# A change to a kernel

A Trainium2 kernel in Tile. Each change is traced through the code before it is run; then its result is given, and at the end why.

## The inputs

From the reference program:

~~~python
D_MODEL = 1024
BATCH = 1
SEQ = 256
DEPTH = 2
HEAD_DIM = 64
N_MIXERS = 2
DSW_GROUPS = ((128, 1), (512, 4), (2048, 16))
DSW_N_GROUPS = len(DSW_GROUPS)
DSW_HEADS_PER_GROUP = D_MODEL // (2 * HEAD_DIM)
DSW_HEADS = DSW_N_GROUPS * DSW_HEADS_PER_GROUP
DSW_OUT_WIDTH = DSW_HEADS_PER_GROUP * HEAD_DIM
MOBA_HEADS = D_MODEL // HEAD_DIM
MOBA_BLOCK = 256
MOBA_TOPK = 3
MOBA_Q_CHUNK = 32
D_FF = 4 * D_MODEL
REL_BUCKETS = 32
REL_MAX_DISTANCE = 2048
BIAS_HEADS = max(DSW_HEADS, MOBA_HEADS)
N_A_LAYERS = (DEPTH + 1) // 2
N_B_LAYERS = DEPTH // 2
EPS = 1e-6
NEG = -1e30
SCALE = HEAD_DIM ** -0.5
kernel_name = "hybrid_dilated_moba_sqrelu"
_drawn_inputs = setup_inputs
def setup_inputs(seed: int = 0) -> dict:
    key = jax.random.key(seed)
    ks = jax.random.split(key, 16)
    D = D_MODEL
    nrm = lambda k, shape, s: jax.random.normal(k, shape, jnp.float32) * s
    a_qkv_cols = 3 * DSW_HEADS * HEAD_DIM
    b_qkv_cols = 3 * MOBA_HEADS * HEAD_DIM
    return {
        "x": nrm(ks[0], (BATCH, SEQ, D), 1.0),
        "rel_bias": nrm(ks[1], (REL_BUCKETS, BIAS_HEADS), 0.3),
        "norm_mix": 1.0 + nrm(ks[2], (DEPTH, D), 0.02),
        "norm_ffn": 1.0 + nrm(ks[3], (DEPTH, D), 0.02),
        "a_w_qkv": nrm(ks[4], (N_A_LAYERS, D, a_qkv_cols), D ** -0.5),
        "a_q_gain": 1.0 + nrm(ks[5], (N_A_LAYERS, HEAD_DIM), 0.02),
        "a_k_gain": 1.0 + nrm(ks[6], (N_A_LAYERS, HEAD_DIM), 0.02),
        "a_w_o": nrm(ks[7], (N_A_LAYERS, DSW_OUT_WIDTH, D), DSW_OUT_WIDTH ** -0.5),
        "b_w_qkv": nrm(ks[8], (N_B_LAYERS, D, b_qkv_cols), D ** -0.5),
        "b_q_gain": 1.0 + nrm(ks[9], (N_B_LAYERS, HEAD_DIM), 0.02),
        "b_k_gain": 1.0 + nrm(ks[10], (N_B_LAYERS, HEAD_DIM), 0.02),
        "b_w_o": nrm(ks[11], (N_B_LAYERS, MOBA_HEADS * HEAD_DIM, D), (MOBA_HEADS * HEAD_DIM) ** -0.5),
        "ffn_w1": nrm(ks[12], (DEPTH, D, D_FF), D ** -0.5),
        "ffn_w2": nrm(ks[13], (DEPTH, D_FF, D), 0.5 * D_FF ** -0.5),
    }
def setup_inputs(seed=0):
    import zlib
    import numpy as np
    out = dict(_drawn_inputs(seed))
    spreads = {}
    factors = {'norm_mix': 5.769,
     'norm_ffn': 3.67,
     'a_q_gain': 8.0,
     'a_k_gain': 8.0,
     'b_q_gain': 8.0,
     'b_k_gain': 8.0}
    for name, (base, spread) in spreads.items():
        noise = np.random.default_rng([zlib.crc32(name.encode()), seed]).standard_normal(out[name].shape)
        drawn = base * np.exp(spread * noise) if base else spread * noise
        out[name] = __import__('jax').numpy.asarray(drawn.astype(out[name].dtype))
    for name, factor in factors.items():
        out[name] = (out[name] * factor).astype(out[name].dtype)
    return out
~~~

## The kernel

This version passes the check below.

~~~python
import math
from contextlib import ExitStack
import numpy as np
import concourse.bass as bass
import concourse.tile as tile
from concourse import mybir
from concourse.masks import make_identity
from concourse._compat import with_exitstack
F32 = mybir.dt.float32
F32R = mybir.dt.float32r
AF = mybir.ActivationFunctionType
ALU = mybir.AluOpType
AX = mybir.AxisListType
P = 128
S = 256
NT = 2
D = 1024
HD = 64
DFF = 4096
REL_BUCKETS = 32
REL_MAX_DISTANCE = 2048
GROUPS = ((128, 1), (512, 4), (2048, 16))
NG = 3
HG = 8
HB = 16
EPS = 1e-6
NEG = -1e30
NV = 512
RAW = 5
SPLIT = 7
NPT = 10
def _constants():
    dist = 255 - np.arange(NV)
    n = np.maximum(dist, 0)
    half = REL_BUCKETS // 2
    large = half + (np.log(np.maximum(n, 1) / half) / math.log(REL_MAX_DISTANCE / half) * half).astype(np.int64)
    bucket = np.where(n < half, n, np.minimum(large, REL_BUCKETS - 1))
    onehot = (np.arange(REL_BUCKETS)[:, None] == bucket[None, :]).astype(np.float32)
    mask_a = np.zeros((NG * HG, NV), np.float32)
    for g, (window, dil) in enumerate(GROUPS):
        ok = (dist >= 0) & (dist <= window) & (dist % dil == 0)
        mask_a[g * HG:(g + 1) * HG] = np.where(ok, 0.0, NEG)[None, :]
    mask_b = np.broadcast_to(np.where(dist >= 0, 0.0, NEG)[None, :], (HB, NV)).astype(np.float32)
    return onehot, mask_a, mask_b
@with_exitstack
def trunk(ctx, tc, x, rel_bias, norm_mix, norm_ffn, a_w_qkv, a_q_gain, a_k_gain, a_w_o,
          b_w_qkv, b_q_gain, b_k_gain, b_w_o, ffn_w1, ffn_w2, onehot, mask_a, mask_b, out):
    nc = tc.nc
    const = ctx.enter_context(tc.tile_pool(name="const", bufs=1))
    wp = ctx.enter_context(tc.tile_pool(name="wp", bufs=1))
    act = ctx.enter_context(tc.tile_pool(name="act", bufs=1))
    small = ctx.enter_context(tc.tile_pool(name="small", bufs=6))
    dram = ctx.enter_context(tc.tile_pool(name="dram", bufs=1, space=bass.MemoryType.DRAM))
    ps = ctx.enter_context(tc.tile_pool(name="ps", bufs=1, space=bass.MemoryType.PSUM))
    ctx.enter_context(tc.manual_schedule())
    def bank(tag, name):
        return ps.tile([P, 512], F32, tag=tag, bufs=2, name=name)
    def work(tag, bufs, name):
        return act.tile([P, 512], F32, tag=tag, bufs=bufs, name=name)
    units, index = [], {}
    def plan(key, src, rows, gain=None):
        for k in range(rows // 256):
            index[key, k] = len(units)
            units.append((src[k * 256:(k + 1) * 256], None if gain is None else gain + 2 * k))
    order_a = [[(w, g, hf) for w, g in two] for hf in range(2)
               for two in ((("q", 0), ("q", 1)), (("q", 2), ("k", 0)), (("k", 1), ("k", 2)))]
    order_a += [[("v", 0, 0), ("v", 1, 0)], [("v", 2, 0), ("v", 2, 1)], [("v", 0, 1), ("v", 1, 1)]]
    order_b = [[(w, c, 0), (w, c, 1)] for w, c in (("q", 0), ("k", 0), ("q", 1), ("k", 1), ("v", 0), ("v", 1))]
    def plan_qkv(layer, w, order, n, gain):
        for i, ((what, g, hf), (what2, g2, hf2)) in enumerate(order):
            c0 = ("qkv".index(what) * n + g) * 512 + hf * 256
            step = ("qkv".index(what2) * n + g2) * 512 + hf2 * 256 - c0
            src = w[:, c0:c0 + 512] if step == 256 else \
                w[:, c0 - hf * 256:c0 - hf * 256 + 2 * step].rearrange("k (a n) -> k a n", n=step)[:, :, hf * 256:hf * 256 + 256]
            plan((layer, i), src, D, gain)
    def plan_ffn(i):
        def up(j):
            plan(("up", i, j), ffn_w1[i][:, j * 512:(j + 1) * 512], D, 16 + 8 * i)
        up(0)
        for j in range(8):
            if j < 7:
                up(j + 1)
            for n in range(2):
                plan(("down", i, j, n), ffn_w2[i][j * 512:(j + 1) * 512, n * 512:(n + 1) * 512], 512)
    plan_qkv("a", a_w_qkv[0], order_a, NG, 0)
    for n in range(2):
        plan(("wo", "a", n, 0), a_w_o[0][:, n * 512:(n + 1) * 512], 512)
    plan_ffn(0)
    plan_qkv("b", b_w_qkv[0], order_b, 2, 8)
    for hc in range(2):
        for n in range(2):
            plan(("wo", "b", n, hc), b_w_o[0][hc * 512:(hc + 1) * 512, n * 512:(n + 1) * 512], 512)
    plan_ffn(1)
    raw, split = {}, {}
    done = set()
    st = {"dma": 0, "hi": 0, "lo": 0, "asked": 0, "first": 0, "beat": 0, "seq": 0}
    later = []
    def next_dma():
        i = st["dma"]
        if i >= len(units):
            return
        raw[i] = wp.tile([P, 2, 512], F32, tag="raw", bufs=RAW, name=f"raw_{i}")
        src = units[i][0]
        if len(src.shape) == 2:
            src, dst = src.rearrange("(c p) n -> p c n", p=P), raw[i]
        else:
            src, dst = src.rearrange("(c p) a n -> p c a n", p=P), raw[i].rearrange("p c (a n) -> p c a n", a=2)
        if i < 4 or len(src.shape) == 4:
            for c in range(2):
                nc.sync.dma_start(dst[:, c], src[:, c])
        else:
            nc.sync.dma_start(dst, src)
        st["dma"] += 1
    def parts(s):
        i, c = divmod(s, 2)
        return raw[i][:, c, :], split[i][0][:, c, :], split[i][1][:, c, :], units[i][1]
    def next_hi():
        i, c = divmod(st["hi"], 2)
        if i >= len(units) or i >= st["first"] + SPLIT:
            return False
        if c == 0:
            split[i] = (wp.tile([P, 2, 512], F32R, tag="hi", bufs=SPLIT, name=f"hi_{i}"),
                        wp.tile([P, 2, 512], F32R, tag="lo", bufs=SPLIT, name=f"lo_{i}"))
        w, hi, _, gain = parts(st["hi"])
        if gain is None:
            nc.scalar.activation(hi, w, AF.Copy)
        else:
            nc.scalar.activation(hi, w, AF.Copy, scale=gt[:, gain + c:gain + c + 1])
        st["hi"] += 1
        return True
    def next_lo():
        c = st["lo"] % 2
        w, hi, lo, gain = parts(st["lo"])
        if gain is None:
            nc.vector.tensor_sub(lo, w, hi.bitcast(F32))
        else:
            nc.vector.scalar_tensor_tensor(lo, w, gt[:, gain + c:gain + c + 1], hi.bitcast(F32),
                                           op0=ALU.mult, op1=ALU.subtract)
        st["lo"] += 1
        if c == 1:
            next_dma()
    def next_slice():
        more = next_hi()
        if st["lo"] < st["hi"] - (1 if more else 0):
            next_lo()
    def weight(key, k):
        i = index[key, k // 2]
        s = 2 * i + k % 2
        st["asked"] = max(st["asked"], s + 1)
        while st["hi"] <= s:
            assert next_hi(), (key, k)
        while st["lo"] <= s:
            next_lo()
        return split[i][0][:, k % 2, :], split[i][1][:, k % 2, :]
    def used(key, k):
        done.add(index[key, k // 2])
        while st["first"] in done:
            st["first"] += 1
    def defer(beats, fn):
        st["seq"] += 1
        later.append((st["beat"] + beats, st["seq"], fn))
    def beat(n=1):
        for _ in range(n):
            st["beat"] += 1
            while True:
                due = sorted(e for e in later if e[0] <= st["beat"])
                if not due:
                    break
                later.remove(due[0])
                due[0][2]()
            if st["beat"] % 2 == 0 or st["lo"] < st["asked"] + 4:
                next_slice()
    def flush():
        while later:
            e = min(later)
            later.remove(e)
            e[2]()
    def mm3(acc, a, b, first, last):
        nc.tensor.matmul(acc, lhsT=a[0], rhs=b[0], start=first, stop=False)
        nc.tensor.matmul(acc, lhsT=a[0], rhs=b[1], start=False, stop=False)
        nc.tensor.matmul(acc, lhsT=a[1], rhs=b[0], start=False, stop=last)
    h = const.tile([P, NT, D], F32, name="h")
    xv = x[0].rearrange("(p t) d -> p t d", t=NT)
    gst = const.tile([36, P], F32, name="gst")
    nc.scalar.dma_start(gst[0:16, :], norm_mix.rearrange("l (c p) -> (l c) p", p=P))
    nc.sync.dma_start(h[:, 0, 0:512], xv[:, 0, 0:512])
    nc.sync.dma_start(h[:, 1, 0:512], xv[:, 1, 0:512])
    for _ in range(2):
        next_dma()
    nc.sync.dma_start(h[:, :, 512:], xv[:, :, 512:])
    for _ in range(RAW - 2):
        next_dma()
    idle = work("z", 4, "idle")[:, 0:P]
    nc.vector.memset(idle, 0.0)
    warm_ps = bank("o", "warm_ps")
    def keep_warm(n):
        for _ in range(n):
            nc.tensor.matmul(warm_ps[:, 0:P], lhsT=idle, rhs=idle, start=True, stop=True)
    ident = const.tile([P, P], F32, name="ident")
    make_identity(nc, ident)
    rev = const.tile([P, P], F32, name="rev")
    nc.gpsimd.memset(rev, 0.0)
    nc.gpsimd.affine_select(out=rev, in_=rev, compare_op=ALU.not_equal, fill=1.0, base=-(P - 1),
                            pattern=[[1, P]], channel_multiplier=1)
    spread = const.tile([P, S + 1], F32, name="spread")
    nc.gpsimd.memset(spread, 0.0)
    nc.gpsimd.affine_select(out=spread, in_=spread, compare_op=ALU.not_equal, fill=1.0, base=1,
                            pattern=[[-1, S + 1]], channel_multiplier=2)
    mhalf = const.tile([P, 16], F32, name="mhalf")
    nc.gpsimd.memset(mhalf, -0.5)
    warm = const.tile([P, 1], F32, name="warm")
    nc.scalar.activation(warm, ident[:, 0:1], AF.Exp)
    gt = const.tile([P, 36], F32, name="gt")
    gqk = {}
    def gains(r0, r1, name):
        gps = bank("tp", f"gps_{name}")
        nc.tensor.transpose(out=gps[:, r0:r1], in_=gst[r0:r1, :], identity=ident[r0:r1, r0:r1])
        nc.vector.tensor_copy(gt[:, r0:r1], gps[:, r0:r1])
    keep_warm(6)
    gains(0, 16, "mix")
    def other_gains():
        rest = const.tile([20, P], F32, name="rest")
        nc.sync.dma_start(rest[0:16, :], norm_ffn.rearrange("l (c p) -> (l c) p", p=P))
        for i, g in enumerate((a_q_gain, a_k_gain, b_q_gain, b_k_gain)):
            src = bass.AP(tensor=g.tensor, offset=g.offset, ap=[[HD, 1], [0, 2], [1, HD]])
            nc.sync.dma_start(rest[16 + i:17 + i, :].rearrange("o (j d) -> o j d", j=2), src)
        def turned():
            gps = bank("tp", "gps_rest")
            nc.tensor.transpose(out=gps[:, 0:20], in_=rest, identity=ident[0:20, 0:20])
            nc.vector.tensor_copy(gt[:, 16:36], gps[:, 0:20])
            for i, layer in enumerate("ab"):
                gqk[layer] = const.tile([P, 1], F32, name=f"gqk_{layer}")
                nc.vector.scalar_tensor_tensor(gqk[layer], gt[:, 32 + 2 * i:33 + 2 * i], HD ** -0.5,
                                               gt[:, 33 + 2 * i:34 + 2 * i], op0=ALU.mult, op1=ALU.mult)
        defer(6, turned)
    vdram_a = dram.tile([NG * HG, 2, NV // 2], F32, name="vdram_a")
    vdram_b = dram.tile([HB, NV], F32, name="vdram_b")
    def bias_vectors():
        rel = const.tile([REL_BUCKETS, NG * HG], F32, name="rel")
        oh = work("pT", NPT, "oh")[:REL_BUCKETS]
        nc.sync.dma_start(rel, rel_bias)
        nc.sync.dma_start(oh, onehot)
        for layer, n, mask, dst in (("a", NG * HG, mask_a, vdram_a), ("b", HB, mask_b, vdram_b)):
            mv = work("pT", NPT, f"mv_{layer}")
            nc.sync.dma_start(mv[:n], mask)
            def vectors(layer=layer, n=n, dst=dst, mv=mv):
                vps = bank("tp", f"vps_{layer}")
                nc.tensor.matmul(vps[:n], lhsT=rel[:, :n], rhs=oh, start=True, stop=True)
                vec = work("pT", NPT, f"vec_{layer}")
                if layer == "a":
                    nc.vector.tensor_add(vec[:n].rearrange("r (b a) -> r a b", b=2),
                                         vps[:n].rearrange("r (a b) -> r a b", b=2),
                                         mv[:n].rearrange("r (a b) -> r a b", b=2))
                    nc.sync.dma_start(dst.rearrange("r b a -> r (b a)"), vec[:n])
                else:
                    nc.vector.tensor_add(vec[:n], vps[:n], mv[:n])
                    nc.sync.dma_start(dst, vec[:n])
            defer(8 if layer == "a" else 12, vectors)
    def load_bias(layer, p):
        b = act.tile([P, 2, 640], F32, tag="bias", bufs=2, name=f"bias_{layer}_{p}")
        if layer == "a":
            for blk, (g, y, off) in enumerate(((0, 0, 0), (0, 1, 0), (1, 1, 0), (2, 1, 0), (0, 0, 1))):
                src = bass.AP(tensor=vdram_a.tensor, offset=vdram_a.offset + ((g * HG + 2 * p) * 2 + y) * 256 + off,
                              ap=[[1, P], [512, 2], [1, P]])
                nc.sync.dma_start(b[:, :, blk * P:(blk + 1) * P], src)
        else:
            for c0, n, y in ((0, S, 0), (S, P, P)):
                src = bass.AP(tensor=vdram_b.tensor, offset=vdram_b.offset + 2 * p * NV + y,
                              ap=[[1, P], [NV, 2], [1, n]])
                nc.sync.dma_start(b[:, :, c0:c0 + n], src)
        return b
    u = {}
    rstd = {}
    def norm_transpose(which, half, t, natural):
        if t == 0:
            u[half] = tuple(act.tile([P, 4, S], F32R, tag=f"u{half}{s}", bufs=1, name=f"u{s}_{which}_{half}")
                            for s in ("h", "l"))
        tp = bank("tp", f"ut_{which}_{half}_{t}")
        for c in range(4):
            k = 4 * half + c
            nc.tensor.transpose(out=tp[:, c * P:(c + 1) * P], in_=h[:, t, k * P:(k + 1) * P], identity=ident)
        hi, lo = u[half]
        i = tp.rearrange("p (c q) -> p c q", c=4)
        if natural:
            hi, lo = (z.rearrange("p c (q t) -> p t c q", t=NT)[:, t] for z in (hi, lo))
        else:
            hi, lo = (z[:, :, t * P:(t + 1) * P] for z in (hi, lo))
        nc.scalar.activation(hi, i, AF.Copy)
        nc.vector.tensor_sub(lo, i, hi.bitcast(F32))
    def norm_scale(which, natural):
        ss = small.tile([P, NT], F32, tag="ss", name=f"ss_{which}")
        for t in range(NT):
            sq = act.tile([P, D], F32, tag="junk", bufs=1, name=f"sq_{which}_{t}")
            nc.scalar.activation(sq, h[:, t, :], AF.Square, accum_out=ss[:, t:t + 1])
        if natural:
            sp = bank("tp", f"ssn_{which}")
            for t in range(NT):
                for b in range(2):
                    c0 = P * t + 1 - b
                    nc.tensor.matmul(sp[:, t:t + 1], lhsT=spread[:, c0:c0 + P], rhs=ss[:, b:b + 1],
                                     start=b == 0, stop=b == 1)
            ss = sp[:, 0:NT]
        ms = small.tile([P, NT], F32, tag="ms", name=f"ms_{which}")
        nc.vector.tensor_scalar(ms, ss, 1.0 / D, EPS, op0=ALU.mult, op1=ALU.add)
        r = small.tile([P, NT], F32, tag="rstd", name=f"rstd_{which}")
        if which % 2:
            nc.vector.reciprocal(r, ms)
        else:
            nc.gpsimd.tensor_tensor(r, ms, mhalf[:, 0:NT], op=ALU.pow)
        for t in range(NT):
            rstd[t] = r[:, t:t + 1]
    def norm_half(which, half, natural=False, lead=2):
        for t in range(NT):
            defer(lead + t, lambda t=t: norm_transpose(which, half, t, natural))
        if half == 1:
            defer(lead + 4, lambda: norm_scale(which, natural))
    def ux(k, cols):
        hi, lo = u[k // 4]
        return hi[:, k % 4, cols], lo[:, k % 4, cols]
    V, T, oT = {}, {}, {}
    def project(layer, order):
        ng = NG if layer == "a" else 2
        for what in "qk":
            T[what] = act.tile([P, ng, 4, S], F32, tag=f"{what}T", bufs=1, name=f"{what}T_{layer}")
        for g in range(ng):
            V[g] = act.tile([P, NT, 512], F32, tag="v", bufs=3, name=f"v_{layer}{g}")
        for n, pieces in enumerate(order):
            key = (layer, n)
            nm = f"{layer}{n}"
            acc = {}
            passes = [(0, range(4)), (1, range(4)), (0, range(4, 8)), (1, range(4, 8))] if n == 0 else \
                [(0, range(8)), (1, range(8))]
            norms = pieces[0][0] != "v"
            if norms:
                rs = act.tile([P, NT, 8], F32, tag="rs", bufs=3, name=f"rs_{nm}")
            zs = {}
            for t, ks in passes:
                if t not in acc:
                    acc[t] = bank("acc", f"acc_{nm}_{t}")
                for k in ks:
                    mm3(acc[t], ux(k, slice(t * P, (t + 1) * P)), weight(key, k), k == 0, k == 7)
                    if t == 1 and k % 2:
                        used(key, k)
                    beat()
                if ks[-1] != 7:
                    continue
                if not norms:
                    def values(t=t, acc=acc, pieces=pieces):
                        for i, (_, g, hf) in enumerate(pieces):
                            nc.scalar.activation(V[g][:, t, hf * S:(hf + 1) * S], acc[t][:, i * S:(i + 1) * S],
                                                 AF.Copy, scale=rstd[t])
                    defer(1, values)
                    continue
                def raw_heads(t=t, acc=acc, nm=nm, zs=zs, rs=rs):
                    z = zs[t] = work("z", 4, f"z_{nm}_{t}")
                    nc.scalar.activation(z, acc[t], AF.Copy, scale=rstd[t])
                    sq = act.tile([P, D], F32, tag="junk", bufs=1, name=f"hsq_{nm}_{t}")[:, :512]
                    nc.scalar.activation(sq, z, AF.Square)
                    defer(2, lambda: nc.vector.tensor_reduce(
                        rs[:, t, :], sq.rearrange("p (h d) -> p h d", d=HD), op=ALU.add, axis=AX.X))
                defer(1, raw_heads)
            if norms:
                head_norm(layer, pieces, nm, rs, zs)
    def head_norm(layer, pieces, nm, rs, zs):
        box = {}
        def scale():
            nc.vector.tensor_scalar(rs, rs, 1.0 / HD, EPS, op0=ALU.mult, op1=ALU.add)
            r = box["r"] = act.tile([P, NT, 8], F32, tag="r", bufs=3, name=f"r_{nm}")
            nc.gpsimd.tensor_tensor(r, rs, mhalf.rearrange("p (a b) -> p a b", a=NT), op=ALU.pow)
        def normed(t):
            z = zs[t].rearrange("p (h d) -> p h d", d=HD)
            nc.vector.tensor_tensor(z, z, box["r"][:, t, :].unsqueeze(2).to_broadcast([P, 8, HD]), op=ALU.mult)
        def turned(t):
            tp = bank("tp", f"t_{nm}_{t}")
            for i in range(4):
                nc.tensor.transpose(out=tp[:, i * P:(i + 1) * P], in_=zs[t][:, i * P:(i + 1) * P],
                                    identity=rev if pieces[i // 2][0] == "q" else ident)
            def keep():
                for i, (what, g, hf) in enumerate(pieces):
                    o = T[what][:, g, 2 * hf:2 * hf + 2, t * P:(t + 1) * P]
                    p = tp[:, i * S:(i + 1) * S].rearrange("p (a q) -> p a q", a=2)
                    if what == "k":
                        nc.vector.tensor_copy(o, p)
                    else:
                        nc.scalar.activation(o, p, AF.Copy, scale=gqk[layer])
            defer(1, keep)
        defer(4, scale)
        for t in range(NT):
            defer(10 + t, lambda t=t: normed(t))
            defer(12 + t, lambda t=t: turned(t))
    def attend(layer):
        npair = 4 if layer == "a" else 8
        steps = [(p, a, t) for p in range(npair) for a in range(2) for t in range(NT)] if layer == "a" else \
            [(p, a, None) for p in range(npair) for a in range(2)]
        nst = len(steps) // npair
        bias, probs, turned, o, den, ob = {}, {}, {}, {}, {}, {}
        def blocks(a, t):
            if layer == "b":
                return [(1, None, 0), (1, None, 1), (0, None, 0)]
            own = [(t, g, t) for g in range(NG)]
            return own + [(0, 0, 1)] if t == 0 else [(1, 0, 0)] + own
        def logits(n):
            p, a, t = steps[n]
            sp = bank("s", f"s_{layer}_{n}")
            L = work("L", 3, f"L_{layer}_{n}")
            bl = blocks(a, t)
            w = len(bl) * P
            rows = slice(a * HD, (a + 1) * HD)
            for i, (qt, g, kt) in enumerate(bl):
                c, pr = (g, p) if layer == "a" else (p // 4, p % 4)
                nc.tensor.matmul(sp[:, i * P:(i + 1) * P], lhsT=T["q"][rows, c, pr, qt * P:(qt + 1) * P],
                                 rhs=T["k"][rows, c, pr, kt * P:(kt + 1) * P], start=True, stop=True)
            if n % nst == 0:
                den[p] = small.tile([P, NT, 2], F32, tag="den", name=f"den_{layer}_{p}")
                o[p] = bank("o", f"o_{layer}_{p}")
            nmax = small.tile([P, NT], F32, tag="nmax", name=f"nmax_{layer}_{n}")
            off = P if layer == "a" and t == 0 else 0
            rows_of = []
            for qt in range(NT):
                mine = [i for i in range(len(bl)) if bl[i][0] == qt]
                if mine:
                    rows_of.append((qt, L[:, mine[0] * P:(mine[-1] + 1) * P]))
            def biased():
                nc.vector.tensor_add(L[:, :w], sp[:, :w], bias[p][:, a, off:off + w])
                for qt, lv in rows_of:
                    nc.vector.tensor_reduce(nmax[:, qt:qt + 1], lv, op=ALU.max, axis=AX.X, negate=True)
                if n % nst == nst - 1 and p + 2 < npair:
                    bias[p + 2] = load_bias(layer, p + 2)
            def exps():
                for qt, lv in rows_of:
                    nc.scalar.activation(lv, lv, AF.Exp, bias=nmax[:, qt:qt + 1], accum_out=den[p][:, qt, a:a + 1])
            defer(1, biased)
            defer(3, exps)
            probs[n] = L
        def turn(n):
            p, a, t = steps[n]
            w = len(blocks(a, t)) * P
            tp = bank("tp", f"pt_{layer}_{n}")
            for i in range(w // P):
                nc.tensor.transpose(out=tp[:, i * P:(i + 1) * P], in_=probs[n][:, i * P:(i + 1) * P], identity=ident)
            pT = turned[n] = work("pT", NPT, f"pT_{layer}_{n}")
            def keep():
                if layer == "b" and n % 2:
                    nc.vector.tensor_copy(pT[:, :w], tp[:, :w])
                else:
                    nc.scalar.activation(pT[:, :w], tp[:, :w], AF.Copy)
            defer(1, keep)
        def weigh(n):
            p, a, t = steps[n]
            bl = blocks(a, t)
            for i, (qt, g, kt) in enumerate(bl):
                v = V[g if layer == "a" else p // 4]
                col = ((p % 4) * 2 + a) * HD
                nc.tensor.matmul(o[p][:, (qt * 2 + a) * HD:(qt * 2 + a + 1) * HD], lhsT=turned[n][:, i * P:(i + 1) * P],
                                 rhs=v[:, kt, col:col + HD], start=i == 0 or bl[i - 1][0] != qt,
                                 stop=i == len(bl) - 1 or bl[i + 1][0] != qt)
            if n % nst == nst - 1:
                rd = small.tile([P, 4], F32, tag="rd", name=f"rd_{layer}_{p}")
                nc.vector.reciprocal(rd, den[p].rearrange("p t i -> p (t i)"))
                z = ob[p] = act.tile([P, S], F32, tag="ob", bufs=2, name=f"ob_{layer}_{p}")
                nc.vector.tensor_tensor(z.rearrange("p (a d) -> p a d", d=HD),
                                        o[p][:, 0:S].rearrange("p (a d) -> p a d", d=HD),
                                        rd.unsqueeze(2).to_broadcast([P, 4, HD]), op=ALU.mult)
        def finish(p):
            if p % 4 == 0:
                oT[p // 4] = tuple(act.tile([P, 4, S], F32R, tag="ol", bufs=4, name=f"o{s}_{layer}_{p}") for s in "hl")
            tp = bank("tp", f"ot_{layer}_{p}")
            for t in range(NT):
                nc.tensor.transpose(out=tp[:, t * P:(t + 1) * P], in_=ob[p][:, t * P:(t + 1) * P], identity=rev)
            hi, lo = (z[:, p % 4, :] for z in oT[p // 4])
            i = tp[:, 0:S]
            if layer == "b":
                hi, lo = (z.rearrange("p (b t q) -> p t q b", b=2, t=2) for z in (hi, lo))
                i = i.rearrange("p (t q b) -> p t q b", t=2, b=2)
            nc.scalar.activation(hi, i, AF.Copy)
            nc.vector.tensor_sub(lo, i, hi.bitcast(F32))
        def first_bias():
            for p in range(2):
                bias[p] = load_bias(layer, p)
        return first_bias, logits, turn, weigh, finish
    def wo_group(layer, n, acc, hc, ks, nhc):
        for k in ks:
            key = ("wo", layer, n, hc)
            for t in range(NT):
                q = slice(t * P, (t + 1) * P)
                hi, lo = oT[hc]
                mm3(acc[t], (hi[:, k, q], lo[:, k, q]), weight(key, k),
                    hc == 0 and k == 0, hc == nhc - 1 and k == 3)
                if t == 1 and k % 2:
                    used(key, k)
                beat()
    def add_half(n, acc, scale=None):
        for t in range(NT):
            hs = h[:, t, n * 512:(n + 1) * 512]
            if scale is None:
                nc.vector.tensor_add(hs, acc[t], hs)
            else:
                nc.vector.scalar_tensor_tensor(hs, acc[t], scale[t], hs, op0=ALU.mult, op1=ALU.add)
    def ffn(i, after):
        hid, y = {}, {}
        def up(j):
            key = ("up", i, j)
            hh, hl = hid[j] = tuple(act.tile([P, 4, S], F32R, tag="ol", bufs=4, name=f"h{s}_{i}_{j}") for s in "hl")
            first = j == 0
            banks = {}
            def relu2(b, c0, n):
                w = n * S
                r = work("z", 4, f"r_{i}_{j}_{b}")[:, :w]
                defer(1, lambda: nc.scalar.activation(r, banks[b][:, :w], AF.Relu))
                ho, lo = (z[:, c0:c0 + n, :].rearrange("p c q -> p (c q)") for z in (hh, hl))
                defer(3, lambda: nc.vector.tensor_mul(r, r, r))
                defer(5, lambda: nc.scalar.activation(ho, r, AF.Copy))
                defer(7, lambda: nc.vector.tensor_sub(lo, r, ho.bitcast(F32)))
            for c, ks in [(c, r) for r in (range(4), range(4, 8)) for c in range(4)] if first else \
                    [(c, range(8)) for c in range(4)]:
                b, off = (c, 0) if first else (c // 2, c % 2 * S)
                if b not in banks:
                    banks[b] = bank("acc" if b < 2 else "o", f"up_{i}_{j}_{b}")
                o = banks[b][:, off:off + S]
                for k in ks:
                    whi, wlo = weight(key, k)
                    uh, ul = ux(k, slice(0, S))
                    cols = slice(c * P, (c + 1) * P)
                    nc.tensor.matmul(o, lhsT=whi[:, cols], rhs=uh, start=k == 0, stop=False)
                    nc.tensor.matmul(o, lhsT=whi[:, cols], rhs=ul, start=False, stop=False)
                    nc.tensor.matmul(o, lhsT=wlo[:, cols], rhs=uh, start=False, stop=k == 7)
                    if c == 3 and k % 2:
                        used(key, k)
                    if k % 2:
                        beat()
                if ks[-1] == 7 and first:
                    relu2(b, c, 1)
                elif ks[-1] == 7 and c % 2:
                    relu2(b, c - 1, 2)
        def down(j):
            hh, hl = hid[j]
            for n in range(2):
                key = ("down", i, j, n)
                if j == 0:
                    y[n] = [bank("so"[n], f"y_{i}_{n}_{t}") for t in range(NT)]
                for k in range(4):
                    for t in range(NT):
                        q = slice(t * P, (t + 1) * P)
                        mm3(y[n][t], (hh[:, k, q], hl[:, k, q]), weight(key, k), j == 0 and k == 0, j == 7 and k == 3)
                        if t == 1 and k % 2:
                            used(key, k)
                        beat()
                if j == 7:
                    after(n, y[n])
        up(0)
        for j in range(8):
            if j < 7:
                up(j + 1)
            down(j)
    for t in range(NT):
        norm_transpose(0, 0, t, False)
        keep_warm(1)
    keep_warm(2)
    for t in range(NT):
        defer(4 + t, lambda t=t: norm_transpose(0, 1, t, False))
    defer(9, lambda: norm_scale(0, False))
    defer(12, other_gains)
    defer(14, bias_vectors)
    def place(layer, logit_at, turn_at, weigh_at):
        first_bias, logits, turn, weigh, finish = attend(layer)
        nst = 4 if layer == "a" else 2
        defer(30 if layer == "a" else 2, first_bias)
        for n in range(16):
            defer(logit_at(n), lambda n=n: logits(n))
            defer(turn_at(n), lambda n=n: turn(n))
            defer(weigh_at(n), lambda n=n: weigh(n))
            if n % nst == nst - 1:
                defer(weigh_at(n) + 2, lambda n=n: finish(n // nst))
    place("a", lambda n: 64 + 7 * n if n < 8 else 113 + 4 * (n - 8),
          lambda n: 70 + 7 * n if n < 8 else 118 + 4 * (n - 8),
          lambda n: 130 + 2 * n if n < 8 else 146 + 3 * (n - 8) // 4)
    project("a", order_a)
    acc = {0: [bank("acc", f"wo_a_0_{t}") for t in range(NT)]}
    wo_group("a", 0, acc[0], 0, [0, 1], 1)
    acc[1] = [bank("s", f"wo_a_1_{t}") for t in range(NT)]
    wo_group("a", 1, acc[1], 0, [0, 1], 1)
    wo_group("a", 0, acc[0], 0, [2], 1)
    wo_group("a", 0, acc[0], 0, [3], 1)
    add_half(0, acc[0])
    norm_half(1, 0, lead=1)
    wo_group("a", 1, acc[1], 0, [2, 3], 1)
    add_half(1, acc[1])
    norm_half(1, 1)
    def to_second(n, y):
        add_half(n, y, rstd)
        norm_half(2, n, natural=True, lead=3 if n == 0 else 2)
    ffn(0, to_second)
    place("b", lambda n: 48 + 4 * n if n < 8 else 80 + 3 * (n - 8),
          lambda n: 53 + 4 * n if n < 8 else 84 + 3 * (n - 8),
          lambda n: 82 + 2 * n if n < 8 else max(98 + n - 8, 86 + 3 * (n - 8)))
    project("b", order_b)
    acc = {0: [bank("acc", f"wo_b_0_{t}") for t in range(NT)]}
    wo_group("b", 0, acc[0], 0, range(4), 2)
    acc[1] = [bank("s", f"wo_b_1_{t}") for t in range(NT)]
    wo_group("b", 1, acc[1], 0, range(4), 2)
    wo_group("b", 0, acc[0], 1, range(4), 2)
    add_half(0, acc[0])
    norm_half(3, 0, lead=3)
    wo_group("b", 1, acc[1], 1, range(4), 2)
    add_half(1, acc[1])
    norm_half(3, 1)
    ov = out[0].rearrange("(p t) d -> p t d", t=NT)
    def to_out(n, y):
        for t in range(NT):
            hs = h[:, t, n * 512:(n + 1) * 512]
            nc.vector.scalar_tensor_tensor(hs, y[t], rstd[t], hs, op0=ALU.mult, op1=ALU.add)
            nc.sync.dma_start(ov[:, t, n * 512:(n + 1) * 512], hs)
    ffn(1, to_out)
    flush()
_INS = ["x", "rel_bias", "norm_mix", "norm_ffn", "a_w_qkv", "a_q_gain", "a_k_gain", "a_w_o",
        "b_w_qkv", "b_q_gain", "b_k_gain", "b_w_o", "ffn_w1", "ffn_w2"]
def kernel(**inputs):
    import concourse.bacc as _bacc
    from concourse.bass_utils import run_bass_kernel_spmd as _run
    nc = _bacc.Bacc("TRN2", target_bir_lowering=False, num_devices=1)
    arrays, args = {}, []
    def give(name, a):
        a = np.ascontiguousarray(a)
        arrays[f"in_{name}_dram"] = a
        args.append(nc.dram_tensor(f"in_{name}_dram", a.shape, mybir.dt.from_np(a.dtype), kind="ExternalInput").ap())
    for name in _INS:
        give(name, inputs[name])
    for name, a in zip(("onehot", "mask_a", "mask_b"), _constants()):
        give(name, a)
    args.append(nc.dram_tensor("out_0_dram", (1, S, D), F32, kind="ExternalOutput").ap())
    with tile.TileContext(nc) as tc:
        trunk(tc, *args)
    r = _run(nc, [arrays], core_ids=[0])
    return r.results[0]["out_0_dram"]
~~~

## The check

Each version is built for the chip and then run in the instruction-level simulator with its race detector on. The run must end, and the outputs must be finite and agree with the reference within bounds. A version can fail by a data race, a semaphore race, a deadlock, NaN or inf, wrong values, a read of memory that it has not written, or a refusal by the build. The simulator fills memory that was never written with NaN and refuses most reads of bytes that still belong to an earlier tile. Tile gives a tile its slot at its first write; tiles of one tag take their slots in the order in which the code first writes them, while other ready work may be reordered; a deadlock over slots is found when the kernel is built.

## Change 1, to the kernel above

~~~diff
--- before.py
+++ after.py
@@ -190,6 +190,13 @@
     nc.sync.dma_start(h[:, :, 512:], xv[:, :, 512:])
     for _ in range(RAW - 2):
         next_dma()
+    rest = const.tile([20, P], F32, name="rest")
+    nc.sync.dma_start(rest[0:16, :], norm_ffn.rearrange("l (c p) -> (l c) p", p=P))
+    for i, g in enumerate((a_q_gain, a_k_gain, b_q_gain, b_k_gain)):
+        src = bass.AP(tensor=g.tensor, offset=g.offset, ap=[[HD, 1], [0, 2], [1, HD]])
+        nc.sync.dma_start(rest[16 + i:17 + i, :].rearrange("o (j d) -> o j d", j=2), src)
+    rel = const.tile([REL_BUCKETS, NG * HG], F32, name="rel")
+    nc.sync.dma_start(rel, rel_bias)
     idle = work("z", 4, "idle")[:, 0:P]
     nc.vector.memset(idle, 0.0)
     warm_ps = bank("o", "warm_ps")
@@ -219,26 +226,17 @@
     keep_warm(6)
     gains(0, 16, "mix")
     def other_gains():
-        rest = const.tile([20, P], F32, name="rest")
-        nc.sync.dma_start(rest[0:16, :], norm_ffn.rearrange("l (c p) -> (l c) p", p=P))
-        for i, g in enumerate((a_q_gain, a_k_gain, b_q_gain, b_k_gain)):
-            src = bass.AP(tensor=g.tensor, offset=g.offset, ap=[[HD, 1], [0, 2], [1, HD]])
-            nc.sync.dma_start(rest[16 + i:17 + i, :].rearrange("o (j d) -> o j d", j=2), src)
-        def turned():
-            gps = bank("tp", "gps_rest")
-            nc.tensor.transpose(out=gps[:, 0:20], in_=rest, identity=ident[0:20, 0:20])
-            nc.vector.tensor_copy(gt[:, 16:36], gps[:, 0:20])
-            for i, layer in enumerate("ab"):
-                gqk[layer] = const.tile([P, 1], F32, name=f"gqk_{layer}")
-                nc.vector.scalar_tensor_tensor(gqk[layer], gt[:, 32 + 2 * i:33 + 2 * i], HD ** -0.5,
-                                               gt[:, 33 + 2 * i:34 + 2 * i], op0=ALU.mult, op1=ALU.mult)
-        defer(6, turned)
+        gps = bank("tp", "gps_rest")
+        nc.tensor.transpose(out=gps[:, 0:20], in_=rest, identity=ident[0:20, 0:20])
+        nc.vector.tensor_copy(gt[:, 16:36], gps[:, 0:20])
+        for i, layer in enumerate("ab"):
+            gqk[layer] = const.tile([P, 1], F32, name=f"gqk_{layer}")
+            nc.vector.scalar_tensor_tensor(gqk[layer], gt[:, 32 + 2 * i:33 + 2 * i], HD ** -0.5,
+                                           gt[:, 33 + 2 * i:34 + 2 * i], op0=ALU.mult, op1=ALU.mult)
     vdram_a = dram.tile([NG * HG, 2, NV // 2], F32, name="vdram_a")
     vdram_b = dram.tile([HB, NV], F32, name="vdram_b")
     def bias_vectors():
-        rel = const.tile([REL_BUCKETS, NG * HG], F32, name="rel")
         oh = work("pT", NPT, "oh")[:REL_BUCKETS]
-        nc.sync.dma_start(rel, rel_bias)
         nc.sync.dma_start(oh, onehot)
         for layer, n, mask, dst in (("a", NG * HG, mask_a, vdram_a), ("b", HB, mask_b, vdram_b)):
             mv = work("pT", NPT, f"mv_{layer}")
@@ -255,7 +253,7 @@
                 else:
                     nc.vector.tensor_add(vec[:n], vps[:n], mv[:n])
                     nc.sync.dma_start(dst, vec[:n])
-            defer(8 if layer == "a" else 12, vectors)
+            defer(10 if layer == "a" else 14, vectors)
     def load_bias(layer, p):
         b = act.tile([P, 2, 640], F32, tag="bias", bufs=2, name=f"bias_{layer}_{p}")
         if layer == "a":
@@ -287,19 +285,26 @@
             hi, lo = (z[:, :, t * P:(t + 1) * P] for z in (hi, lo))
         nc.scalar.activation(hi, i, AF.Copy)
         nc.vector.tensor_sub(lo, i, hi.bitcast(F32))
+    def norm_squares(which, half):
+        if half == 0:
+            rstd["ss"] = small.tile([P, NT, 2], F32, tag="ss", name=f"ss_{which}")
+        for t in range(NT):
+            sq = act.tile([P, 512], F32, tag="junk", bufs=2, name=f"sq_{which}_{half}_{t}")
+            nc.scalar.activation(sq, h[:, t, half * 512:(half + 1) * 512], AF.Square,
+                                 accum_out=rstd["ss"][:, t, half:half + 1])
     def norm_scale(which, natural):
-        ss = small.tile([P, NT], F32, tag="ss", name=f"ss_{which}")
-        for t in range(NT):
-            sq = act.tile([P, D], F32, tag="junk", bufs=1, name=f"sq_{which}_{t}")
-            nc.scalar.activation(sq, h[:, t, :], AF.Square, accum_out=ss[:, t:t + 1])
+        s2 = rstd["ss"]
         if natural:
             sp = bank("tp", f"ssn_{which}")
             for t in range(NT):
                 for b in range(2):
                     c0 = P * t + 1 - b
-                    nc.tensor.matmul(sp[:, t:t + 1], lhsT=spread[:, c0:c0 + P], rhs=ss[:, b:b + 1],
+                    nc.tensor.matmul(sp[:, 2 * t:2 * t + 2], lhsT=spread[:, c0:c0 + P], rhs=s2[:, b, :],
                                      start=b == 0, stop=b == 1)
-            ss = sp[:, 0:NT]
+            s2 = small.tile([P, NT, 2], F32, tag="ssn", name=f"ssn_{which}_sb")
+            nc.vector.tensor_copy(s2.rearrange("p t i -> p (t i)"), sp[:, 0:4])
+        ss = small.tile([P, NT], F32, tag="sum", name=f"sum_{which}")
+        nc.vector.tensor_add(ss, s2[:, :, 0], s2[:, :, 1])
         ms = small.tile([P, NT], F32, tag="ms", name=f"ms_{which}")
         nc.vector.tensor_scalar(ms, ss, 1.0 / D, EPS, op0=ALU.mult, op1=ALU.add)
         r = small.tile([P, NT], F32, tag="rstd", name=f"rstd_{which}")
@@ -312,8 +317,9 @@
     def norm_half(which, half, natural=False, lead=2):
         for t in range(NT):
             defer(lead + t, lambda t=t: norm_transpose(which, half, t, natural))
+        defer(lead + 3, lambda: norm_squares(which, half))
         if half == 1:
-            defer(lead + 4, lambda: norm_scale(which, natural))
+            defer(lead + 7, lambda: norm_scale(which, natural))
     def ux(k, cols):
         hi, lo = u[k // 4]
         return hi[:, k % 4, cols], lo[:, k % 4, cols]
@@ -354,7 +360,7 @@
                 def raw_heads(t=t, acc=acc, nm=nm, zs=zs, rs=rs):
                     z = zs[t] = work("z", 4, f"z_{nm}_{t}")
                     nc.scalar.activation(z, acc[t], AF.Copy, scale=rstd[t])
-                    sq = act.tile([P, D], F32, tag="junk", bufs=1, name=f"hsq_{nm}_{t}")[:, :512]
+                    sq = act.tile([P, 512], F32, tag="junk", bufs=2, name=f"hsq_{nm}_{t}")
                     nc.scalar.activation(sq, z, AF.Square)
                     defer(2, lambda: nc.vector.tensor_reduce(
                         rs[:, t, :], sq.rearrange("p (h d) -> p h d", d=HD), op=ALU.add, axis=AX.X))
@@ -387,7 +393,7 @@
         defer(4, scale)
         for t in range(NT):
             defer(10 + t, lambda t=t: normed(t))
-            defer(12 + t, lambda t=t: turned(t))
+            defer(13 + t, lambda t=t: turned(t))
     def attend(layer):
         npair = 4 if layer == "a" else 8
         steps = [(p, a, t) for p in range(npair) for a in range(2) for t in range(NT)] if layer == "a" else \
@@ -478,17 +484,17 @@
             for p in range(2):
                 bias[p] = load_bias(layer, p)
         return first_bias, logits, turn, weigh, finish
-    def wo_group(layer, n, acc, hc, ks, nhc):
-        for k in ks:
+    def wo_group(layer, n, acc, hc, ks, nhc, by_tile=False):
+        order = [(k, t) for t in range(NT) for k in ks] if by_tile else [(k, t) for k in ks for t in range(NT)]
+        for k, t in order:
             key = ("wo", layer, n, hc)
-            for t in range(NT):
-                q = slice(t * P, (t + 1) * P)
-                hi, lo = oT[hc]
-                mm3(acc[t], (hi[:, k, q], lo[:, k, q]), weight(key, k),
-                    hc == 0 and k == 0, hc == nhc - 1 and k == 3)
-                if t == 1 and k % 2:
-                    used(key, k)
-                beat()
+            q = slice(t * P, (t + 1) * P)
+            hi, lo = oT[hc]
+            mm3(acc[t], (hi[:, k, q], lo[:, k, q]), weight(key, k),
+                hc == 0 and k == 0, hc == nhc - 1 and k == 3)
+            if t == 1 and k % 2:
+                used(key, k)
+            beat()
     def add_half(n, acc, scale=None):
         for t in range(NT):
             hs = h[:, t, n * 512:(n + 1) * 512]
@@ -538,8 +544,9 @@
                 key = ("down", i, j, n)
                 if j == 0:
                     y[n] = [bank("so"[n], f"y_{i}_{n}_{t}") for t in range(NT)]
-                for k in range(4):
-                    for t in range(NT):
+                tail = i == 1 and j == 7 and n == 1
+                for k, t in [(k, t) for t in range(NT) for k in range(4)] if tail else \
+                        [(k, t) for k in range(4) for t in range(NT)]:
                         q = slice(t * P, (t + 1) * P)
                         mm3(y[n][t], (hh[:, k, q], hl[:, k, q]), weight(key, k), j == 0 and k == 0, j == 7 and k == 3)
                         if t == 1 and k % 2:
@@ -552,15 +559,17 @@
             if j < 7:
                 up(j + 1)
             down(j)
+    norm_squares(0, 0)
     for t in range(NT):
         norm_transpose(0, 0, t, False)
         keep_warm(1)
     keep_warm(2)
     for t in range(NT):
-        defer(4 + t, lambda t=t: norm_transpose(0, 1, t, False))
+        defer(2 + t, lambda t=t: norm_transpose(0, 1, t, False))
+    defer(6, lambda: norm_squares(0, 1))
     defer(9, lambda: norm_scale(0, False))
-    defer(12, other_gains)
-    defer(14, bias_vectors)
+    defer(14, other_gains)
+    defer(16, bias_vectors)
     def place(layer, logit_at, turn_at, weigh_at):
         first_bias, logits, turn, weigh, finish = attend(layer)
         nst = 4 if layer == "a" else 2
@@ -572,11 +581,11 @@
             if n % nst == nst - 1:
                 defer(weigh_at(n) + 2, lambda n=n: finish(n // nst))
     place("a", lambda n: 64 + 7 * n if n < 8 else 113 + 4 * (n - 8),
-          lambda n: 70 + 7 * n if n < 8 else 118 + 4 * (n - 8),
-          lambda n: 130 + 2 * n if n < 8 else 146 + 3 * (n - 8) // 4)
+          lambda n: 70 + 7 * n if n < 8 else 119 + 4 * (n - 8),
+          lambda n: 130 + 7 * n // 4 if n < 8 else 146 + 3 * (n - 8) // 4)
     project("a", order_a)
     acc = {0: [bank("acc", f"wo_a_0_{t}") for t in range(NT)]}
-    wo_group("a", 0, acc[0], 0, [0, 1], 1)
+    wo_group("a", 0, acc[0], 0, [0, 1], 1, True)
     acc[1] = [bank("s", f"wo_a_1_{t}") for t in range(NT)]
     wo_group("a", 1, acc[1], 0, [0, 1], 1)
     wo_group("a", 0, acc[0], 0, [2], 1)
@@ -595,7 +604,7 @@
           lambda n: 82 + 2 * n if n < 8 else max(98 + n - 8, 86 + 3 * (n - 8)))
     project("b", order_b)
     acc = {0: [bank("acc", f"wo_b_0_{t}") for t in range(NT)]}
-    wo_group("b", 0, acc[0], 0, range(4), 2)
+    wo_group("b", 0, acc[0], 0, range(4), 2, True)
     acc[1] = [bank("s", f"wo_b_1_{t}") for t in range(NT)]
     wo_group("b", 1, acc[1], 0, range(4), 2)
     wo_group("b", 0, acc[0], 1, range(4), 2)
@@ -607,9 +616,12 @@
     ov = out[0].rearrange("(p t) d -> p t d", t=NT)
     def to_out(n, y):
         for t in range(NT):
-            hs = h[:, t, n * 512:(n + 1) * 512]
-            nc.vector.scalar_tensor_tensor(hs, y[t], rstd[t], hs, op0=ALU.mult, op1=ALU.add)
-            nc.sync.dma_start(ov[:, t, n * 512:(n + 1) * 512], hs)
+            for i in range(2 if n == 1 and t == 1 else 1):
+                w = 256 if n == 1 and t == 1 else 512
+                c0 = n * 512 + i * w
+                hs = h[:, t, c0:c0 + w]
+                nc.vector.scalar_tensor_tensor(hs, y[t][:, i * w:(i + 1) * w], rstd[t], hs, op0=ALU.mult, op1=ALU.add)
+                (nc.scalar if i else nc.sync).dma_start(ov[:, t, c0:c0 + w], hs)
     ffn(1, to_out)
     flush()
 _INS = ["x", "rel_bias", "norm_mix", "norm_ffn", "a_w_qkv", "a_q_gain", "a_k_gain", "a_w_o",
~~~

### Trace

**Step 1: hunks in order.**
- `rest` and `rel` become top-level `const` tiles, loaded on `nc.sync` after the raw prefetches.
- `other_gains` loses its inner `defer(6, turned)`. `bias_vectors` loses its `rel` load, and its `vectors` go from 8/12 to 10/14.
- `norm_squares` writes `ss` as [P,2,2]. Tag `junk` goes from 1x[P,1024] to 2x[P,512]. `norm_scale` gains tags `ssn` and `sum`.
- `norm_half` puts squares at lead+3 and the scale at lead+7. Head `turned` moves from 12+t to 13+t.
- `wo_group` gains `by_tile`; `down` gains `tail`; the opening defers and `place("a")` get new beats.
- `to_out` splits the last store in two, the second on `nc.scalar`.

**Step 2: `rest` and `rel`.** Does each have a writer before its first read? `rest[0:16]` and four `rest[16 + i:17 + i]` DMAs fill all 20 rows. `rel` [32,24] takes `rel_bias`, whose width is max(24,16)=24. The transpose of `rest` is emitted at beat 14, and the matmul on `rel` at beat 26. Tile derives the waits. `gqk` is made at beat 14 and is first read by a head `keep` at beat 30. Columns 16:36 of `gt` are needed only by the "up" units, which follow 36 qkv and 4 wo units.

**Step 3: bias to DRAM.** `bias_vectors` runs at 16, so layer a's vector DMA is emitted at 26 and layer b's at 30. `first_bias` reads `vdram_a` at 30, after the write at 26. `vdram_b` is read only once layer b starts. The margin shrank but the order is kept.

**Step 4: sums of squares.** Are both halves written before the add?
- Norm 0: `norm_squares(0, 0)` is immediate, half 1 is at 6, the scale at 9. The first `scale=rstd[t]` is at 13, since pass 3 of piece 0 ends at beat 12.
- Norm 1: half 0 has lead 1, so its squares come at +4, inside the 4 beats of `wo_group("a", 1, ..., [2, 3], 1)`. Half 1 follows at +5, the scale at +9.
- Norm 2: half 0 squares at +6, inside the 8 beats of the n=1 down loop; the scale is at +9 against raw heads at +13.
- Norm 3: half 0 at +6, inside 8 beats.

All four elements of `ss` are written first. Norm 2's scale rebinds `rstd` only after `add_half(1, y, rstd)` was emitted.

**Step 5: the natural path.** `sp[:, 2 * t:2 * t + 2]` receives two matmuls, start at b=0 and stop at b=1. The second group's start clears the bank's written-bits, but group t=0 is then complete, and the Trainium skill's PSUM page says the clear leaves the data. `rhs=s2[:, b, :]` is [P,2], as the output is. DVE copies four columns into the `ssn` tile and adds the halves from SBUF. Shapes agree.

**Step 6: transposes of half 1.** For norm 0 they are at 2 and 3, and k=4 is first consumed after beat 8. `u` is written in time.

**Step 7: later `turned`, heads.** For a piece ending at B, keeps run at B+14 and B+15.
- Layer a: piece 2 (B=48) keeps at 62 and 63, logits(0) at 64; piece 5 (B=96) keeps at 110 and 111, logits(8) at 113.
- Layer b: piece 1 (B=32) ends at 47, logits(0) at 48; piece 3 (B=64) ends at 79, logits(8) at 80.

Every T slice is written first, by one beat at the closest. The `z` tiles are read until B+14, and piece n+2 first needs a slot at B+25.

**Step 8: `tp` slots.** Can a third tile arrive before a release? At 77 come turn(1) and `turned(0)` of piece 3; at 78 `turned(1)` precedes both keeps. PE then waits for a keep on ACT. That keep needs only transposes already issued, and a pT slot that is free at n=1. No edge runs back to the waiting transpose, so this is a stall and not a cycle. At 30 the `vps_b` add is emitted before the piece-0 `turned(1)`.

**Step 9: pT slots, the place where a cycle could close.** Keeps: 71 for n=0, 120 for n=7 and n=8, then 124, 128, 132, 136, 140, 144, 148. Weighs for n<8: 130, 131, 133, 135, 137, 138, 140, 142. Tile n=10 finds ten live, so keep(10) at 128 waits for weigh(0) at 130. ACT then holds back later `hi` splits; does PE need one before weigh(0)? The matmuls of those two beats use the first two slices of piece 8, and `st["lo"] < st["asked"] + 4` keeps the splits about four ahead. weigh(0) needs V[2] only at t=0, written at 121, and V[0] at t=1, written at 113. So weigh(0) issues. keep(11) at 132 follows weigh(1) at 131; n=12 at 136 follows 133; n=15 at 148 follows weigh(5) at 138. L: n=10 is first written at 122, after turn(7) at 119. No cycle.

**Step 10: weigh and finish.** weigh(8) at 146 follows the last `values` at 145. weigh(15) is at 151, keep(15) at 148. Finishes: 137, 144, 150, 153. `by_tile` reads k=0 and k=1 after beat 144; k=2 comes after 152 and k=3 after 154.

**Step 11: `by_tile` in layer b, and `tail`.** k=3 at t=0 is emitted after beat 99; finish(3) is at 98. `used` fires only at t=1, so weights read twice stay held; two units sit inside SPLIT=7. Each t has its own bank, with start at k=0 and stop at k=3 still first and last. `tail` keeps the same flags.

**Step 12: `junk` and stores.** Two 512-wide buffers; raw-head squares are released by the reduce two beats later, and their tiles come at least four beats apart. `to_out` covers columns 512:768 and 768:1024 for t=1, with matching `y` slices and disjoint DRAM.

**Step 13: space in bytes per partition.** wp: 20480+57344=77824. act: 8192+6144+20480+10240+16384+4096+24576+12288+384+2048+16384=121216. const, 32-byte padded: about 11712. small: eight tags x 6 x 32=1536. Total 212288, against about 212,800. It fits by about 500, on that padding.

**Step 14: weighing.** No fault was met. The riskiest access is logits(0) reading T, one beat after the moved keep; `defer(13 + t, ...)` with `defer(1, keep)` ends at 63 against 64. Residual risk lies in the narrow space and the pT stall. The forecast is a pass.

Verdict before the run: it passes the check (chance of passing: 88 in 100).

### Result

The version passed the check.

## Why change 1 passed

A near version read memory that it had not written, or went out of bounds:

~~~text
RuntimeError: Attempt to read data for sbuf tensor oh_a_0_1462 (id: 251) accessed memory that's uninitialized
~~~

From that version to this one:

~~~diff
--- before.py
+++ after.py
@@ -583,5 +583,5 @@
     place("a", lambda n: 64 + 7 * n if n < 8 else 113 + 4 * (n - 8),
           lambda n: 70 + 7 * n if n < 8 else 119 + 4 * (n - 8),
-          lambda n: 130 + 2 * n if n < 8 else 146 + 3 * (n - 8) // 4)
+          lambda n: 130 + 7 * n // 4 if n < 8 else 146 + 3 * (n - 8) // 4)
     project("a", order_a)
     acc = {0: [bank("acc", f"wo_a_0_{t}") for t in range(NT)]}
~~~

The place at issue is the first `wo_group` of layer a. `project("a", ...)` runs 9 x 16 = 144 beats. With `by_tile` the order is (0,0), (1,0), (0,1), (1,1), so k=1, t=0 is emitted after beat 145 and before beat 146. The earlier order put it after 146.

That matmul reads `oT[0][:, 1]`, which only `finish(1)` writes, at `weigh_at(7) + 2`. With `130 + 7 * n // 4`, `weigh_at(7)` is 142 and `finish(1)` falls at 144, before the read.

The near version kept `130 + 2 * n`: `weigh_at(7)` is 144 and `finish(1)` is at 146, one emission after the k=1, t=0 read. The message names `oh_a_0`, which is `f"o{s}_{layer}_{p}"` for the high half of `oT[0]`, the first operand `mm3` reads. The reading instruction is not named, but the beat count makes this matmul the likely one.

The rule comes from the code and the message: a read emitted before its only writer has no dependency to wait on. In the passing kernel the same `130 + 2 * n` was safe because k=1 came third, after the beat-146 work.

On a chip. No chip run of this version is shown, and a pass in the simulator leaves that open.

The trace in hindsight. Step 10 decided it: finishes at 137, 144, 150, 153, with `by_tile` reading k=0 and k=1 after beat 144. More exactly, the first k=1 read follows beat 145, so `finish(1)` leads it by one beat. That is as narrow as the margin which step 14 gives `logits(0)` and ranks as riskiest, and step 14 does not mention it.

Step 14 is wrong in a detail: the keep at 63 writes the t=1 columns of piece 2, which layer a's `logits(0)` does not read. It reads the t=0 columns, kept at 62, so that margin is two beats; the one-beat cases of step 7 are layer b, 47 against 48 and 79 against 80. Step 2's "only" also passes over columns 32:36 of `gt`, which the `gqk` products read right after the copy. Neither slip hides a fault, and the other recounted beats, slots and byte sums agree.

The result settles the doubts left open: the build found the space, and the pT and `tp` stalls of steps 8 and 9 close no cycle. Step 13 rests on the assumed padding, and step 9's "about four ahead" is an estimate.

To carry over. When a loop over matmuls is reordered in a kernel whose producers are deferred by beat, recount the beat of each slice's first read against the beat of the deferred call that writes it. Here a read moved one place earlier needed its writer moved too.
